# Hybrid attention, memory cross-attention and gated feed-forward transformer block

A Trainium2 kernel in Tile, and a series of changes to it. Each change is traced through the code, then its result is given.

The kernel normalizes 512 tokens of width 2048 and projects them. It then runs compressed, selected and windowed attention heads beside gated linear attention, adds cross-attention to a memory, and ends in a gated feed-forward layer. The fp32 operands of the large products are split into a high and a low F32R part, and `mm3` accumulates three matmuls per product in PSUM; the feed-forward layers use seven products of combined blocks instead of eight. Generators in `flows` interleave small steps with the projections, one `flows.tick` at a time, and `flows.marks` releases DMAs that form weight sums in DRAM. The gate and up products run in 11 passes of two `phase` calls, where `extra` hangs more work on chosen `kp` values. Data dependencies and slot releases are tracked by the framework, and `tc.issue_after` and `tc.add_manual_dep` add chosen orderings.

## The inputs

The reference program's inputs, by name, type and shape:

~~~text
x: float32 [1, 512, 2048]
mem: float32 [1, 256, 2048]
g_mix: float32 [1, 2048]
w_in: float32 [1, 2048, 5672]
b_nsa_gate: float32 [1, 24]
g_q: float32 [1, 128]
g_kc: float32 [1, 128]
g_ks: float32 [1, 128]
g_kw: float32 [1, 128]
pe_k: float32 [1, 32, 128]
pe_v: float32 [1, 32, 128]
w_ck1: float32 [1, 4096, 256]
w_ck2: float32 [1, 256, 128]
w_cv1: float32 [1, 4096, 256]
w_cv2: float32 [1, 256, 128]
g_nsa_out: float32 [1, 128]
w_gk2: float32 [1, 16, 512]
b_gk: float32 [1, 512]
g_gla_out: float32 [1, 256]
w_out: float32 [1, 2048, 2048]
g_cross: float32 [1, 2048]
g_mem: float32 [1, 2048]
w_cq: float32 [1, 2048, 512]
w_ck: float32 [1, 2048, 512]
w_cv: float32 [1, 2048, 512]
g_cq: float32 [1, 128]
g_ck: float32 [1, 128]
w_co: float32 [1, 512, 2048]
g_ffn: float32 [1, 2048]
w_gu: float32 [1, 2048, 11264]
w_down: float32 [1, 5632, 2048]
~~~

## The kernel

This version passes the check below. Parts that the changes do not touch are left out, as marked.

~~~python
import math
from contextlib import ExitStack
import numpy as np
import concourse.bass as bass
import concourse.tile as tile
from concourse import mybir
from concourse._compat import with_exitstack
F32 = mybir.dt.float32
F32R = mybir.dt.float32r
U32 = mybir.dt.uint32
AF = mybir.ActivationFunctionType
OP = mybir.AluOpType
AX = mybir.AxisListType
T = 512
D = 2048
KT = D // 128
MEM = 256
NT = T // 128
D_FF = 5632
NF = D_FF // 128
KP = KT // 2
NB = D_FF // 512
AHEAD = 150
EVICT = 170
NK = NF // 2
NH = 8
GH = 4
GATE_NORM = 16.0
EPS = 1e-6
HEAD_SCALE = 128.0 ** -0.5
LEVELS = (64, 32, 16, 8, 4, 2, 1)
UM = {s: 128 + 128 * n for n, s in enumerate(LEVELS)}
POFF = (0, 128, 384, 768)
PTB = 1
MIX_ORDER = (0, 1, 4, 5, 2, 3, 8, 9, 10, 11, 12, 6, 13, 14, 15, 7)
IN_ORDER = (1, 2, 8, 3, 9, 4, 10, 5, 11, 6, 12, 7, 13)
TOFF = (0, 512, 896, 1152)
W_SUM, W_NORM, W_LEVEL = 3, 2, 2
LAG = 3
SUMS = ((80, 190, 16), (222, 268, 4), (298, 311, 2), (323, 388, 10))
LATE_SUMS = 12
SV = {}
_n = 0
for _name, _w in (("g_mix", 16), ("g_cross", 16), ("g_mem", 16), ("g_ffn", 16), ("g_q", 1), ("g_kc", 1),
                  ("g_ks", 1), ("g_kw", 1), ("g_nsa", 1), ("g_gla", 2), ("b_gk", 4), ("g_cq", 1), ("g_ck", 1),
                  ("b_gate", 24), ("pe_k", 32), ("pe_v", 32), ("eps", 1), ("one", 1), ("valid", 4)):
    SV[_name] = (_n, _n + _w)
    _n += _w
NSV = _n
@with_exitstack
def hybrid_block(ctx: ExitStack, tc: tile.TileContext, x_t, mem_t, sv, cmat, umask, w_a, w_r67, w_v, w_vg, w_v3,
                 w_vsw, w_gk2, w_c1, w_c2, w_out, w_cq, w_ck, w_cv, w_co, w_gu, w_down, y_t):
    nc = tc.nc
    V, S, G, PE = nc.vector, nc.scalar, nc.gpsimd, nc.tensor
    const = ctx.enter_context(tc.tile_pool(name="const", bufs=1))
    held = ExitStack()
    pool_b = held.enter_context(tc.tile_pool(name="sbb", bufs=1))
    first = ExitStack()
    pool = first.enter_context(tc.tile_pool(name="sba", bufs=1, side="right"))
    LATE = {"X", "P", "PH", "PL", "Q", "n", "e", "st", "ss", "sm", "mn", "cf"}
    dram = ctx.enter_context(tc.tile_pool(name="dram", bufs=8, space=bass.MemoryType.DRAM))
    psp = ctx.enter_context(tc.tile_pool(name="ps", bufs=1, space=bass.MemoryType.PSUM))
    def sb(shape, tag, bufs, dt=F32):
        return (pool_b if tag in LATE else pool).tile(shape, dt, name=tag, tag=tag, bufs=bufs)
    def small(tag, bufs):
        return sb([128, 32], tag, bufs)
    def triple(tag):
        return small(tag, 2)[:, :3 * NT].rearrange("p (a i) -> p a i", i=NT)
    for tag, n, bufs in (("wh", 1024, 3), ("wl", 1024, 3), ("w", 1024, 2)):
        sb([128, n], tag, bufs, F32 if tag == "w" else F32R)
    def bank(tag):
        return psp.tile([128, 512], F32, name=tag, tag=tag, bufs={"mm": 3, "s": 2, "t": 2, "o": 1}[tag])
    BUFS = {"X": 32, "KV": 12, "M": 4, "Q": 4, "st": 4, "e": 2, "q1": 2, "n": 3, "on": 3, "rs": 1, "ss": 1}
    def row(tag, dt=F32):
        return sb([128, 512], tag, BUFS[tag], dt)
    last_mm = [None]
    def mm(*args, **kw):
        last_mm[0] = PE.matmul(*args, **kw)
    class Flows:
        def __init__(self):
            self.now, self.live, self.marks = 0, [], []
        def start(self, gen):
            f = [0, gen]
            self.live.append(f)
            self.step(f)
        def step(self, f):
            try:
                f[0] = self.now + next(f[1])
            except StopIteration:
                self.live.remove(f)
        def tick(self):
            self.now += 1
            while self.marks and self.marks[0][0] <= self.now:
                self.marks.pop(0)[1]()
            for f in list(self.live):
                if f[0] <= self.now:
                    self.step(f)
        def until(self, ready):
            while not ready():
                self.tick()
        def drain(self):
            self.until(lambda: not self.live)
    flows = Flows()
    td = [dram.tile([128, 2048], F32, name="td", tag="td", bufs=NK) for kp in range(NK)]
    def add_quarters(j, accumulate):
        dst = [td[i % NK][:, 1024 * (i // NK):1024 * (i // NK) + 1024] for i in (j, j - NK)]
        def go():
            if accumulate:
                i = G.dma_start(dst[0], dst[1] if j >= NK else w_down[1, j], accum_op=OP.add, max_dma_last_dim=2048)
            else:
                i = G.dma_start(dst[0], w_down[0 if j >= NK else 3, j % NK])
            tc.add_manual_dep(i.ins, last_mm[0].ins.name,
                              mybir.DependencyInfo(mybir.DependencyClass.Sync, mybir.DependencyReason.DATA),
                              reason="in its turn")
        return go
    sums = [add_quarters(j, k) for j in range(2 * NK) for k in range(2)]
    for a, b, n in SUMS:
        flows.marks += [(a + i * (b - a) // (2 * n), sums.pop(0)) for i in range(2 * n)]
    def split(hi, lo, src, gain=None):
        if gain is None:
            return S.copy(hi, src), V.tensor_sub(lo, src, hi)
        return (S.activation(hi, src, AF.Copy, scale=gain),
                V.scalar_tensor_tensor(lo, src, gain, hi, op0=OP.mult, op1=OP.subtract))
    last_cast = [None]
    def split_row(src, gain=None, tag="X"):
        pair = row(tag, F32R), row(tag, F32R)
        last_cast[0] = split(*pair, src, gain)[0]
        return pair
    class Weights:
        def __init__(self, src, cols, cut=1024, ahead=400, raws=(), step=1024):
            self.src, self.cols, self.cut, self.step, self.raws, self.parts = src, cols, cut, step, raws, []
            self.done = False
            if ahead:
                with tc.high_priority(offset=ahead):
                    while len(self.parts) * cut < cols:
                        self.load()
# ... lines 137 to 149 left out
        def __call__(self, a, n):
            if a // self.cut == len(self.parts):
                self.load()
            hi, lo = self.parts[a // self.cut]
            c = a % self.cut
            return hi[:, c:c + n], lo[:, c:c + n]
    def mm3(ps, lhs, rhs, start, stop, again=False):
        mm(ps, lhs[0], rhs[0], start=start, stop=False, skip_group_check=again)
        mm(ps, lhs[0], rhs[1], start=False, stop=False, skip_group_check=again)
        mm(ps, lhs[1], rhs[0], start=False, stop=stop, skip_group_check=again)
    def part(pair, a, n):
        return pair[0][:, a:a + n], pair[1][:, a:a + n]
    held_vecs = const.tile([128, 192], F32, name="vecs")
    vecs = held_vecs[:, :NSV]
    ident = const.tile([128, 128], F32, name="ident")
    cm = pool.tile([128, 640], F32, name="cm")
    nc.sync.dma_start(vecs, sv)
    S.preload_act_table_set("natural_log_exp_and_others")
    ones_r = pool.tile([128, 128], F32R, name="ones_r")
    dist, cdist = cm[:, 0:512], cm[:, 512:640]
    def vec(name, i=0, p=slice(0, 128)):
        a = SV[name][0] + i
        return vecs[p, a:a + 1]
    eps, one = vec("eps"), vec("one")
    ones = pool.tile([128, 64], F32, name="ones")
# ... lines 175 to 182 left out
    V.tensor_scalar(gains[:, 0:1], vec("g_q"), -HEAD_SCALE, None, op0=OP.mult)
    V.tensor_scalar(gains[:, 1:2], vec("g_cq"), HEAD_SCALE, None, op0=OP.mult)
    g_q, g_cq = gains[:, 0:1], gains[:, 1:2]
    def inv_rms(dst, src, n, tmp):
        S.activation(dst, src, AF.Ln, bias=eps, scale=1.0 / n)
        S.activation(dst, dst, AF.Exp, scale=-0.5)
        S.activation(tmp, dst, AF.Square)
        V.scalar_tensor_tensor(tmp, src, n * EPS, tmp, op0=OP.add, op1=OP.mult)
        V.tensor_scalar(tmp, tmp, -0.5 / n, 1.5, op0=OP.mult, op1=OP.add)
        V.tensor_mul(dst, dst, tmp)
    def column_sums(sq, cols=T, tag="n", ps="s", wait=1, ahead=0):
        hi, lo = row(tag, F32R)[:, :cols], row(tag, F32R)[:, :cols]
        with tc.high_priority(offset=ahead):
            split(hi, lo, sq)
        yield wait
        ps = bank(ps)[:, :cols]
        mm(ps, ones_r, hi, start=True, stop=False)
        mm(ps, ones_r, lo, start=False, stop=True)
        return ps
    def token_norm(ss, n, cols=T):
        rs = row("rs")[:, :cols]
        ps = yield from column_sums(ss, cols, ahead=200)
        inv_rms(rs, ps, n, row("n")[:, :cols])
        return rs
    def token_norm_col(ss, n, tiles, more=None):
        ps = bank("s")
        for i in range(tiles):
            mm(ps[:, i:i + 1], ss[:, 128 * i:128 * i + 128], one, start=True, stop=more is None)
            if more is not None:
                mm(ps[:, i:i + 1], more[:, 128 * i:128 * i + 128], one, start=False, stop=True)
        rc = const.tile([128, 8], F32, name="rc", tag="rc", bufs=4)[:, :tiles]
        inv_rms(rc, ps[:, :tiles], n, const.tile([128, 32], F32, name="rt", tag="rt", bufs=1)[:, :tiles])
        return rc
    def head_norm(ps, rs, gain, dst, cols=T):
        q1 = row("q1")[:, :cols]
        if len(rs.shape) == 3:
            V.tensor_mul(q1.rearrange("p (a n) -> p a n", a=2), ps.rearrange("p (a n) -> p a n", a=2), rs)
        else:
            V.tensor_mul(q1, ps, rs)
        sq = row("n")[:, :cols]
        S.activation(sq, q1, AF.Square)
        pn = yield from column_sums(sq, cols, wait=W_SUM)
        r, t = row("n")[:, :cols], row("n")[:, :cols]
        inv_rms(r, pn, 128, t)
        if isinstance(dst, tuple):
            V.scalar_tensor_tensor(t, q1, gain, r, op0=OP.mult, op1=OP.mult)
            split(*dst, t)
        else:
            V.scalar_tensor_tensor(dst, q1, gain, r, op0=OP.mult, op1=OP.mult)
    def wide(dt=F32):
        return sb([128, 544], "KS", 4, dt)
    def project(w, src, cols=T, m=128):
        ps = bank("mm")
        for kt in range(len(src)):
            mm3(ps[:m, :cols], w(m * kt, m), src[kt], start=kt == 0, stop=kt == len(src) - 1)
            if kt % (2 * T // cols) == 1:
                flows.tick()
        return ps[:m, :cols]
    def natural(src, lhs, cols, n, before=None, after=None, tags=("mm", "mm", "o", "mm"), fine=False):
        acc = [bank(tags[i]) for i in range(n)]
        for kq in range(4):
            if before:
                before(kq)
            if fine and kq == 0:
                w = Weights(src[kq], 4 * cols, ahead=0, raws=(("P", 2), ("P", 2)), step=512)
            else:
                w = Weights(src[kq], 4 * cols, 1024 // cols * cols, 20 if fine and kq == 1 else 400)
            for k in range(4):
                kt = 4 * kq + k
                for i in range(n):
                    mm3(acc[i][:, :cols], lhs(kt, i), w(cols * k, cols), start=kt == 0, stop=kt == KT - 1)
                    if i % 2:
                        flows.tick()
            if after:
                after(kq)
        return acc
    def natural_end(acc, a, b, r, dst):
        out = []
        for i, t in enumerate(acc):
            d = dst(i)
            out.append(d)
            if isinstance(d, tuple):
                split(*d, t[:, a:b], r[:, i:i + 1])
            else:
                S.activation(d, t[:, a:b], AF.Copy, scale=r[:, i:i + 1])
        return out
    def spill(t):
        d = dram.tile([128, 512], F32, name="spill")
        G.dma_start(d, t)
        return d
# ... lines 273 to 290 left out
    def x_ahead(kq):
        while kq and len(xg) < min(4 * kq + 4, KT):
            load_x(len(xg))
        if kq == 3:
            flows.start(x_norm())
    def x_lhs(kt, i):
        if kt == len(xg):
            load_x(kt)
        return part(xg[kt], 128 * i, 128)
    norm = {}
    def x_norm():
        norm["row"] = yield from token_norm(ss, D)
        norm["col"] = token_norm_col(ss, D, NT)
# ... lines 304 to 317 left out
    gates = pool.tile([128, NT, 24], F32, name="gates")
    def in_tile(n):
        return project(Weights(w_a[n], 2048), xg)
# ... lines 321 to 351 left out
    fold = pool.tile([128, 64], F32, name="fold")
# ... lines 353 to 355 left out
    def steps(t, *dims):
        return type(t)(t.tensor, t.offset, [t.ap[0], *dims])
    def block(j):
        a = 128 * (j // 2) if j % 2 else 256 + 128 * (j // 2)
        return slice(a, a + 128)
# ... lines 361 to 402 left out
        def level(s, ex):
            def v(t):
                return t.rearrange("p (n t s) -> p n t s", t=2, s=s)
            V.tensor_mul(v(ex)[:, :, 0], v(k)[:, :, 0], v(ex)[:, :, 0])
            if s == 256:
                for a, b in ((256, 384), (384, 256)):
                    V.tensor_mul(ex[:, a:a + 128], q[:, b:b + 128], ex[:, a:a + 128])
            else:
                V.tensor_mul(v(ex)[:, :, 1], v(q)[:, :, 0 if s == 128 else 1], v(ex)[:, :, 1])
            return ex
# ... lines 413 to 558 left out
    def short_rows(n):
        us = []
        for kv in range(2):
            ps = in_tile(n + kv)
            u = row("KV")
            V.tensor_mul(u, ps, rs)
            us.append(u)
        return us
# ... lines 567 to 569 left out
    vc = pool.tile([96, 256], F32R, name="vc")
    done = set()
    def finish(gen, name):
        yield from gen
        done.add(name)
    def compressed_keys(acc):
# ... lines 576 to 583 left out
        inv_rms(rk, pn[:, :64], 128, sk)
        V.scalar_tensor_tensor(sk, pk[:, :64], vec("g_kc"), rk, op0=OP.mult, op1=OP.mult)
        for kv in range(2):
            split(*part(keys[0][kv], 0, 32), sk[:, 32 * kv:32 * kv + 32])
    def compressed_values(acc):
        ht = yield from compress_end(acc)
        h3 = row("q1")[:, :384].rearrange("p (m n) -> p m n", m=2)
        for m in range(2):
            V.tensor_copy(h3[:, m].rearrange("p (k r n) -> p k r n", k=2, r=3),
                          ht[:, m].rearrange("p (k n) -> p k n", k=2)[:, :, None, :].to_broadcast([128, 2, 3, 32]))
        yield 1
        pv = bank("t")
        for kv in range(2):
            for m in range(2):
                mm(pv[:96, 128 * kv:128 * kv + 128], h3[:, m, 96 * kv:96 * kv + 96], c2[:, 1, m, :],
                   start=m == 0, stop=m == 1)
        S.copy(vc, pv[:96, :256])
# ... lines 601 to 603 left out
    for b in range(2):
        for kv in range(2):
            pair = compress_blocks(us, "pe_k", 2 * b + kv)
            ps = in_tile(12 + 2 * b + kv)
            keys[b][kv] = (row("KV", F32R), row("KV", F32R)) if b else (wide(F32R), wide(F32R))
            flows.start(finish(head_norm(ps, rs, vec(("g_ks", "g_kw")[b]), part(keys[b][kv], 0 if b else 32, T)),
                               ("k", b, kv)))
            compress_unit(acc, 0, 2 * b + kv, pair)
    flows.start(finish(compressed_keys(acc), "kc"))
    def nsa_head(h, ps):
        kv = h // 4
        slope = 2.0 ** -(h + 1)
        qn = row("Q", F32R), row("Q", F32R)
        split(*qn, ps, g_q)
        sq = row("n")
        S.activation(sq, ps, AF.Square)
        yield W_SUM
        pn = bank("s")
        for i in range(NT):
            mm(pn[:, i:i + 1], sq[:, 128 * i:128 * i + 128], one, start=True, stop=True)
        qs = triple("qs")
        sc, sl, neg = qs[:, 0], qs[:, 1], qs[:, 2]
        V.tensor_mul(neg, pn[:, :NT], rc2)
        inv_rms(sc, neg, 128, sl)
        V.tensor_mul(sc, sc, rc)
        V.reciprocal(sl, sc)
        V.tensor_scalar(sl, sl, slope, None, op0=OP.mult)
        V.tensor_scalar(neg, sc, -1.0, None, op0=OP.mult)
        yield W_NORM
        while not {"kc", ("k", 0, kv), ("k", 1, kv)} <= done or h and ("s", h - 1) not in done:
            yield 1
        sm = triple("sm")
        mn = triple("mn")
        cf = triple("cf")
        def coefficients(b):
            V.reciprocal(cf[:, b, :], sm[:, b, :])
            V.tensor_mul(cf[:, b, :], cf[:, b, :], gates[:, :, 3 * h + b])
        pc, pc3 = sb([128, NT, 32], "pc", 1), sb([128, NT, 3, 32], "pc3", 1)
        def visible(i, s):
            V.scalar_tensor_tensor(pc[:, i], cdist[:, 32 * i:32 * i + 32], sl[:, i:i + 1], s, op0=OP.mult, op1=OP.add)
        def weigh_blocks():
            V.tensor_reduce(mn[:, 0, :], pc, axis=AX.X, op=OP.min)
            V.tensor_sub(pc, mn[:, 0, :][:, :, None].to_broadcast([128, NT, 32]), pc)
            V.tensor_mul(pc, pc, sc[:, :, None].to_broadcast([128, NT, 32]))
            S.activation(pc, pc, AF.Exp)
            V.reduce_sum(sm[:, 0, :], pc, axis=AX.X)
            coefficients(0)
            V.tensor_mul(pc3, pc[:, :, None, :].to_broadcast([128, NT, 3, 32]),
                         cf[:, 0, :][:, :, None, None].to_broadcast([128, NT, 3, 32]))
        ps_ = []
        def scale(b):
            coefficients(1 + b)
            for i in range(NT):
                n = 128 * (i + 1)
                pi = ps_[b][:, POFF[i]:POFF[i] + n]
                V.tensor_scalar(pi, pi, cf[:, 1 + b, i:i + 1], None, op0=OP.mult)
        for b in range(2):
            p = sb([128, 1280], "P", 2)
            ps_.append(p)
            for i in range(NT):
                n = 128 * (i + 1)
                pi = p[:, POFF[i]:POFF[i] + n]
                S.activation(pi, dist[:, 512 - n:], AF.Copy, scale=sl[:, i:i + 1])
                s = bank("s")
                q = part(qn, 128 * i, 128)
                c = 32 if b == 0 and i < 3 else 0
                mm3(s[:, :c + n], q, part(keys[b][kv], 0 if b or c else 32, c + n), start=True, stop=True)
                if c and i == 0:
                    mm3(s[:, 160:192], part(qn, 384, 128), part(keys[0][kv], 0, 32), start=True, stop=True)
                    visible(3, s[:, 160:192])
                if c:
                    visible(i, s[:, :32])
                s = s[:, c:c + n]
                m = mn[:, 1 + b, i:i + 1]
                V.tensor_tensor_reduce(pi, s, pi, scale=1.0, scalar=3e38, op0=OP.add, op1=OP.min, accum_out=m)
                V.tensor_mul(m, m, sc[:, i:i + 1])
                S.activation(pi, pi, AF.Exp, bias=m, scale=neg[:, i:i + 1], accum_out=sm[:, 1 + b, i:i + 1])
                yield 2 if h < NH - 1 else 1
            if b == 0:
                weigh_blocks()
            scale(b)
        done.add(("s", h))
        while "vc" not in done or h and ("a", h - 1) not in done:
            yield 1
        pct = bank("t")
# ... lines 689 to 694 left out
        for b in range(2):
            pt = sb([128, 1280], "PH", PTB, F32R), sb([128, 1280], "PL", PTB, F32R)
            def turn(j):
                n = 128 * (NT - j)
                tp = bank("t")
                for i in range(j, NT):
                    PE.transpose(tp[:, 128 * (i - j):128 * (i - j) + 128],
                                 ps_[b][:, POFF[i] + 128 * j:POFF[i] + 128 * j + 128], ident)
                split(*part(pt, TOFF[j], n), tp[:, :n])
            def weigh(j):
                n = 128 * (NT - j)
                mm3(o[:, 128 * j:], part(vsw[j], 256 * b + 128 * kv, 128), part(pt, TOFF[j], n),
                    start=False, stop=b == 1 and j == NT - 1)
            turn(0)
            yield 2
            if b == 0:
                o = bank("o")
                mm(o, vc[:, 128 * kv:128 * kv + 128], pcs, start=True, stop=False)
            for j in range(1, NT):
                turn(j)
# ... lines 715 to 774 left out
    mem = {"k": [], "v": []}
    def load_mem(kt, hi, lo, raw, squares):
        t = row(raw)
        (nc.sync if squares else G).dma_start(t, mem_t[:, MEM * kt:MEM * kt + 512])
# ... lines 779 to 808 left out
    def mem_norm():
        s = mem["ss"][:, :MEM]
        V.tensor_add(s, s, mem["ss"][:, MEM:])
        yield 1
        mem["col"] = token_norm_col(s, D, 2)
# ... lines 814 to 862 left out
    for m in range(KT):
        ps = begun[m] if m < 2 else project(Weights(w_out[m], 2048), mixp)
        added = V.tensor_add(xs[m], ps, xs[m])
        if m % 2 == 0:
            x1d.append(dram.tile([128, 1024], F32, name="x1", tag="x1", bufs=KP))
# ... lines 868 to 881 left out
    def cross_norm(ss):
        yield 1
        r = token_norm_col(ss, D, NT)
        r2 = const.tile([128, 8], F32, name="rc", tag="rc", bufs=4)[:, :4]
        V.tensor_mul(r2, r, r)
        rc.extend((r, r2))
    flows.start(cross_norm(ss))
    oc = []
    def cross_head(h, ps, wait):
        if wait:
            yield wait
        q = row("Q", F32R), row("Q", F32R)
        split(*q, ps, g_cq)
# ... lines 895 to 944 left out
    pool1 = ctx.enter_context(tc.tile_pool(name="sb1", bufs=1, side="right", reuse_waits="tile"))
    BUFS2 = {"T2": 8, "raw": 3, "qh": 5, "ql": 4, "PA": 16, "PB": 16, "C": 8, "hT": 1}
    COLS2 = {"raw": 2048, "qh": 1024, "ql": 1024, "PB": 1280}
    def sb1(tag, dt=F32):
        return pool1.tile([128, COLS2.get(tag, 512)], dt, name=tag, tag=tag, bufs=BUFS2[tag])
    for tag in ("T2", "raw", "qh", "ql"):
        sb1(tag)
    pool1.tile([128, 24], F32, name="pad")
    done_split = [None]
    def split_cols(raw, a, n):
        hi, lo = sb1("qh", F32R), sb1("ql", F32R)
        done_split[0] = split(hi[:, :n], lo[:, :n], raw[:, a:a + n])
        return hi, lo
    def wide_weights(src, ahead, queue):
        with tc.high_priority(offset=ahead):
            raw = sb1("raw")
            w = []
            for a in (0, 1024):
                queue.dma_start(raw[:, a:a + 1024], src[:, a:a + 1024])
                w.append(split_cols(raw, a, 1024))
        return lambda a, n: part(w[a // 1024], a % 1024, n)
    def behind(splits, h, wait=0):
        with tc.issue_after(splits[0].ins), tc.issue_after(splits[1].ins):
            flows.start(cross_head(h, qs[h], wait))
    def mem_again(n):
        with tc.high_priority(offset=150):
            load_mem(2 * n, row("X", F32R), row("X", F32R), "st", False)
# ... lines 972 to 976 left out
    def value_weights(j):
        with tc.high_priority(offset=150):
            if j % 2 == 0:
                wv.append(sb1("raw"))
            raw, a = wv[j // 2], 1024 * (j % 2)
            nc.sync.dma_start(raw[:, a:a + 1024], w_cv[j // 2, :, a:a + 1024])
            return split_cols(raw, a, 1024)
# ... lines 984 to 1004 left out
    def co_part(ps, w, m, hs):
        for h in hs:
            mm3(ps, part(w, 256 * h + 128 * (m % 2), 128), oc[h], start=h == 0, stop=h == 3)
    both_raw = {}
    def raw_pair(p):
        both_raw[p] = raw = sb1("raw")
        if p < KP:
            nc.sync.dma_start(raw[:, :1024], w_co[p])
        if 0 <= p - LAG < KP:
            nc.sync.dma_start(raw[:, 1024:1536], w_gu[0, p - LAG, :, 1536:2048])
            nc.sync.dma_start(raw[:, 1536:2048], w_gu[0, p - LAG, :, 0:512])
    def co_weights(p, ahead=60):
        with tc.high_priority(offset=ahead):
            raw_pair(p)
            return split_cols(both_raw[p], 0, 1024)
# ... lines 1020 to 1033 left out
    pool2 = ctx.enter_context(tc.tile_pool(name="sb2", bufs=1, reuse_waits="tile"))
    def sb2(tag, dt=F32):
        return pool2.tile([128, COLS2.get(tag, 512)], dt, name=tag, tag=tag, bufs=BUFS2[tag])
# ... lines 1037 to 1051 left out
    ss, ssd = sb2("hT"), dram.tile([128, 512], F32, name="ss", tag="ss", bufs=1)
    combos, x2d = [], []
    def begin_combos(m, x):
        if m % 2 == 0:
            if m < KT - 2:
                t = sb2("PB")
                both = t[:, 0:512], t[:, 512:1024], t
            else:
                both = sb2("C"), sb2("C")
            combos.append(both)
        both = combos[-1]
        S.activation(both[m % 2], x, AF.Copy, scale=vec("g_ffn", m))
        if m % 2:
            first = sb2("PA", F32R), sb2("PA", F32R)
            combos[-1] = [first, None, both]
            if m < KT - 1:
                q = both[2][:, :1024].rearrange("p (a c) -> p a c", a=2)[:, :, :256]
                split(*[t.rearrange("p (a c) -> p a c", a=2) for t in first], q)
            else:
                for i in range(2):
                    split(*part(first, 256 * i, 256), both[i][:, :256])
    def form_sums(kp):
        both = combos[kp][2]
        a, b = [[t[:, 256 * i:256 * i + 256] for i in range(2)] for t in both[:2]]
        s1 = both[2][:, 1024:] if kp < KP - 1 else sb2("C")[:, :256]
        V.tensor_add(s1, a[1], b[1])
        V.tensor_sub(a[1], a[0], a[1])
        V.tensor_sub(a[0], s1, a[0])
        V.tensor_sub(b[0], b[0], a[0])
        rest = sb2("PB", F32R), sb2("PB", F32R)
        combos[kp][1] = rest
        if kp < KP - 1:
            split(*rest, both[2])
        else:
            split(*part(rest, 0, 512), both[0])
            split(*part(rest, 512, 512), both[1])
            split(*part(rest, 1024, 256), s1)
    def factor(kp, a, i):
        return part(combos[kp][a > 1], 256 * (0, 1, 3, 4, 0, 1, 2)[a] + 128 * i, 128)
    def add_tile(m):
        xr = x1[m]
        if m < 4:
            ps = ps4[m]
        else:
            ps = bank("mm")
            co_part(ps, ws[m // 2], m, range(4))
        V.tensor_add(xr, ps, xr)
        if m % 4 == 0:
            x2d.append(dram.tile([128, 2048], F32, name="x2", tag="x2", bufs=4))
        S.dma_start(x2d[-1][:, 512 * (m % 4):512 * (m % 4) + 512], xr)
        begin_combos(m, xr)
        sq = ss if m == 0 else sb2("C")
        S.activation(sq, xr, AF.Square)
        if m == 1:
            G.dma_start(ssd, sq)
        elif m:
            G.dma_start(ssd if m % 2 else ss, sq, accum_op=OP.add)
    kept = [None] * KP
    def weights_1(n, kp):
        raw = sb1("raw")
        nc.sync.dma_start(raw[:, :1536], w_gu[n, kp, :, 512:2048])
        V.tensor_sub(raw[:, 0:1024], raw[:, 0:1024], raw[:, 512:1536])
        a = split_cols(raw, 0, 1024)
        V.tensor_add(raw[:, 1536:2048], raw[:, 0:512], raw[:, 1024:1536])
        kept[kp] = sb1("T2")
        S.copy(kept[kp], raw[:, 1536:2048])
        b = split_cols(raw, 1024, 1024)
        return part(b, 512, 512), part(b, 0, 512), part(a, 0, 512), part(a, 512, 512)
    def weights_2(n, kp):
        raw = sb1("raw")
        nc.sync.dma_start(raw[:, :1024], w_gu[n, kp, :, 0:1024])
        V.tensor_sub(raw[:, 1024:1536], raw[:, 0:512], kept[kp])
        a = split_cols(raw, 0, 1024)
        b = split_cols(raw, 1024, 512)
        return part(a, 0, 512), part(b, 0, 512), part(a, 512, 512)
    def weights_a(kp):
        p = kp + LAG
        with tc.high_priority(offset=60):
            if p >= KP:
                if p not in both_raw:
                    both_raw[p] = raw = sb1("raw")
                    for i in range(2):
                        if kp + i < KP:
                            nc.sync.dma_start(raw[:, 1024 * i:1024 * i + 512], w_gu[0, kp + i, :, 1536:2048])
                            nc.sync.dma_start(raw[:, 1024 * i + 512:1024 * i + 1024], w_gu[0, kp + i, :, 0:512])
                            both_raw[p + i] = raw
                a = split_cols(both_raw[p], 1024 * ((p - KP) % 2), 1024)
            else:
                a = split_cols(both_raw[p], 1024, 1024)
        return part(a, 0, 512), part(a, 512, 512)
    splits_b = {}
    def weights_b(n, kp):
        raw = sb1("raw")
        nc.sync.dma_start(raw[:, :1536], w_gu[n, kp, :, 512:2048])
        V.tensor_sub(raw[:, 0:1024], raw[:, 0:1024], raw[:, 512:1536])
        a = split_cols(raw, 0, 1024)
        V.tensor_add(raw[:, 1536:2048], raw[:, 0:512], raw[:, 1024:1536])
        kept[kp] = sb1("T2")
        S.copy(kept[kp], raw[:, 1536:2048])
        b = split_cols(raw, 1536, 512)
        splits_b[kp] = done_split[0]
        return part(b, 0, 512), part(a, 0, 512), part(a, 512, 512)
    def weights_c(n, kp):
        raw = sb1("raw")
        nc.sync.dma_start(raw[:, :1024], w_gu[n, kp, :, 0:1024])
        V.tensor_sub(raw[:, 0:512], raw[:, 0:512], kept[kp])
        a = split_cols(raw, 0, 1024)
        return part(a, 0, 512), part(a, 512, 512)
    def product(banks, kp, a, w, start, stop, again):
        for i in range(2):
            mm3(banks[i], factor(kp, a, i), w, start=start, stop=stop, again=again)
    PHASE_1 = (4, 0, 5, 3)
    PHASE_2 = (1, 2, 6)
    def phase(load, banks, plan, middle, last, fresh, ahead, extra, fence=()):
        ws = {}
        def weights(kp):
            with tc.high_priority(offset=AHEAD if kp > 1 else ahead), ExitStack() as behind:
                if kp == 2:
                    for i in fence:
                        behind.enter_context(tc.issue_after(i.ins))
                ws[kp] = load(kp)
        for kp in range(2):
            weights(kp)
        for p, a in enumerate(plan):
            for kp in range(2):
                product(banks[p], kp, a, ws[kp][p], fresh and kp == 0, False, not fresh)
        for kp in range(2, KP):
            weights(kp)
            for p in last if kp == KP - 1 else middle:
                product(banks[p], kp, plan[p], ws[kp][p], False, kp == KP - 1, not fresh)
            for go in extra.get(kp, ()):
                go()
    GRP = [range(g, min(g + 2, NB)) for g in range(0, NB, 2)]
    hd = [dram.tile([128, 7 * 512 * len(g)], F32, name="h", tag=f"h{g[0]}", bufs=1) for g in GRP]
    def turn(hs, n, k, tag="s"):
        def go():
            ps = [bank(tag), bank(tag)]
            for f in range(2):
                c = 256 * k + 128 * f
                for i in range(NT):
                    PE.transpose(ps[f][:, 128 * i:128 * i + 128], hs[i][:, c:c + 128], ident)
            e, o, a, b = [sb1("T2") for _ in range(4)]
            S.copy(e, ps[0])
            S.copy(o, ps[1])
            x, y = slice(0, 256), slice(256, 512)
            V.tensor_sub(a[:, x], e[:, y], o[:, y])
            V.tensor_sub(b[:, x], e[:, x], e[:, y])
            V.tensor_sub(a[:, y], a[:, x], e[:, x])
            V.tensor_add(b[:, y], o[:, x], a[:, y])
            d = hd[n // 2].rearrange("q (p c) -> q p c", p=7)
            c = 512 * (n % 2) + 256 * k
            S.dma_start(d[:, 0, c:c + 256], e[:, x])
            for p, t in ((1, o), (3, a), (5, b)):
                S.dma_start(d[:, p:p + 2, c:c + 256], t.rearrange("q (p c) -> q p c", p=2))
        return go
    first_banks = [bank("t"), bank("t")], [bank("s"), bank("s")]
    def first_products(kp, w):
        for i, banks in enumerate(first_banks):
            product(banks, kp, i, w[i], kp == 0, kp == KP - 1, False)
    for p in range(KP):
        if 1 <= p < KP - 1:
            ws.append(co_weights(p + 1))
        if p >= LAG:
            w = weights_a(p - LAG)
        for m in (2 * p, 2 * p + 1):
            add_tile(m)
        if p >= LAG:
            first_products(p - LAG, w)
        if 0 < p < KP - 1:
            form_sums(p - 1)
    for kp in range(KP - LAG, KP):
        first_products(kp, weights_a(kp))
    tw = {(step, kp): dram.tile([128, 1024], F32, name="tw", tag="tw", bufs=8) for kp in range(4) for step in (1, 3)}
    def make_sum(step, kp, accumulate):
        def go():
            src = ((w_down[0, kp], w_down[1, kp]) if step == 1 else (w_down[2, kp], td[kp][:, 1024:]))[accumulate]
            if accumulate:
                i = G.dma_start(tw[step, kp], src, accum_op=OP.add, max_dma_last_dim=2048)
            else:
                i = G.dma_start(tw[step, kp], src)
            tc.add_manual_dep(i.ins, last_mm[0].ins.name,
                              mybir.DependencyInfo(mybir.DependencyClass.Sync, mybir.DependencyReason.DATA),
                              reason="in its turn")
        return go
    assert len(sums) == 2 * LATE_SUMS
    ready_made = sums + [make_sum(*k, accumulate) for k in tw for accumulate in range(2)]
    def two_sums():
        return {kp: [ready_made.pop(0)] for kp in (3, 7) if ready_made}
    rc2 = []
    gate = []
    hs = None
    fence = ()
    for n in range(NB):
        if n == 0:
            b1, bp = first_banks
            u, c11 = [sb2("C") for _ in range(2)], [sb2("C") for _ in range(2)]
            with tc.high_priority(offset=2 * EVICT):
                for i in range(2):
                    fa = S.copy(u[i], b1[i])
                for i in range(2):
                    fv = V.tensor_add(c11[i], u[i], bp[i])
            bu, b2, b3 = [bank("mm"), bank("mm")], [bank("mm"), bank("o")], [bank("t"), bank("t")]
            def last_sums():
                with tc.high_priority(offset=AHEAD):
                    for kp in (KP - 2, KP - 1):
                        with tc.issue_after(splits_b[kp - KP + 3][0].ins), tc.issue_after(splits_b[kp - KP + 3][1].ins):
                            form_sums(kp)
            phase(lambda kp: weights_b(n, kp), (bu, b2, b3), (4, 5, 3), (1, 2, 0), (0, 1, 2), True, 40,
                  {2: [last_sums]}, (fa, fv))
        else:
            b1 = c11 = [bank("mm"), bank("mm")]
            bu = [bank("s"), bank("s")]
            b2 = [bank("t"), bank("t")]
            b3 = [bank("mm"), bank("o")]
            phase(lambda kp: weights_1(n, kp), (bu, b1, b2, b3), PHASE_1, (2, 3, 1, 0), (1, 0, 2, 3), True, AHEAD, two_sums(),
                  fence)
            u = [sb2("C") for _ in range(2)]
        c22 = [sb2("C") for _ in range(2)]
        with tc.high_priority(offset=EVICT):
            for i in range(2):
                if n:
                    fa = S.copy(u[i], b1[i])
                V.tensor_add(u[i], u[i], bu[i])
            for i in range(2):
                V.tensor_add(c22[i], u[i], b2[i])
            for i in range(2):
                fv = V.tensor_add(c22[i], c22[i], b3[i])
        extra = {}
        if hs:
            extra = {2: [turn(hs, n - 1, 0)], 4: [turn(hs, n - 1, 1)], 6: [lambda: gate.append(last_mm[0])]}
            extra.update(two_sums())
        if n == 0:
            def scales():
                ss2 = sb2("C")
                G.dma_start(ss2, ssd)
                rc2.append(token_norm_col(ss, D, NT, ss2))
            phase(lambda kp: weights_c(n, kp), (b2, b3), (2, 6), (0, 1), (0, 1), False, AHEAD, {3: [scales]}, (fv,))
            rc2 = rc2[0]
        else:
            phase(lambda kp: weights_2(n, kp), (b1, b2, b3), PHASE_2, (1, 0, 2), (0, 1, 2), False, AHEAD, extra,
                  (fa, fv))
        g1, g2 = [sb2("C") for _ in range(2)], [sb2("C") for _ in range(2)]
        with tc.high_priority(offset=EVICT):
            for i in range(2):
                fa = S.activation(g1[i], c11[i], AF.Silu, scale=rc2[:, i:i + 1])
            for i in range(2):
                V.tensor_add(g2[i], u[i], b2[i])
            for i in range(2):
                fv = V.tensor_add(u[i], u[i], b3[i])
        fence = fa, fv
        for i in range(2):
            S.activation(g2[i], g2[i], AF.Silu, scale=rc2[:, 2 + i:3 + i])
        for i in range(2):
            V.scalar_tensor_tensor(g1[i], u[i], rc2[:, i:i + 1], g1[i], op0=OP.mult, op1=OP.mult)
        for i in range(2):
            V.scalar_tensor_tensor(g2[i], c22[i], rc2[:, 2 + i:3 + i], g2[i], op0=OP.mult, op1=OP.mult)
        hs = g1 + g2
    STEPS = ((6,), (0, 3), (4, 5), (1, 2))
    quad = [(i, j) for i in range(2) for j in range(2)]
    groups, dw = {}, {}
    SPLIT_AT = {(1, 3): (1, 6)}
    for s in (1, 2, 3):
# ... lines 1314 to 1317 left out
    def split_h(step, g):
        n = 512 * len(GRP[g])
        for a in STEPS[step]:
            hi, lo = sb2("PB", F32R), sb2("PB", F32R)
            split(hi[:, :n], lo[:, :n], h_raw.pop((a, g))[:, :n])
            groups[a, g] = hi, lo
    def load_h(step, g):
        n = 512 * len(GRP[g])
        for a in STEPS[step]:
            raw = h_raw[a, g] = sb2("PB")
            i = G.dma_start(raw[:, :n], hd[g][:, a * n:a * n + n])
            if step == 0 and g in (2, 3):
                tc.add_manual_dep(i.ins, gate[-1].ins.name,
                                  mybir.DependencyInfo(mybir.DependencyClass.Sync, mybir.DependencyReason.DATA),
                                  reason="in its turn")
        if (step, g) not in SPLIT_AT:
            split_h(step, g)
    def late_splits(step, kp):
        for (s, g), at in SPLIT_AT.items():
            if at == (step, kp):
                with tc.issue_after(done_split[0][0].ins), tc.issue_after(done_split[0][1].ins):
                    split_h(s, g)
    def load_w(step, kp):
# ... lines 1341 to 1365 left out
    def down_product(step, r, kp, which):
        a, c = STEPS[step][r], 256 * (kp % 4)
        fresh = (step, r) != (2, 0)
        for x in which:
            i, j = quad[x]
            mm3(banks[r][x], part(groups[a, kp // 4], c + 128 * i, 128), part(dw[step, kp][r], 512 * j, 512),
                start=fresh and kp == 0, stop=kp == NK - 1, again=not fresh)
# ... lines 1373 to 1387 left out
    def store(x, a, b):
        i, j = quad[x]
        c = 1024 * b + 512 * j
        nc.sync.dma_start(y_t[2 * a + i, :, c:c + 512], res[a, b][x])
    def gather(op, a, b, src, x, last=False, halves=False):
        if halves:
            i, j = quad[x]
# ... lines 1395 to 1402 left out
    def gather_all(*steps):
        for s in steps:
            for x in range(4):
                gather(*s[:4], x, *s[4:])
    ADD, SUB = V.tensor_add, V.tensor_sub
    SETS = ("mm", "o", "t", "t"), ("s", "s", "mm", "mm")
# ... lines 1409 to 1465 left out
_OUT = (4, 128, 2048)
def _a_tiles(w):
    k, n = w.shape
    return np.ascontiguousarray(w.reshape(k // 128, 128, n // 128, 128).transpose(2, 1, 0, 3)).reshape(
        n // 128, 128, k)
def _b_group(w):
    return np.ascontiguousarray(w.reshape(4, 4, 128, w.shape[1]).transpose(0, 2, 1, 3)).reshape(4, 128, -1)
# ... lines 1473 to 1512 left out
    def col(v):
        return v.reshape(-1, 128).T
    sv = np.zeros((128, NSV), f)
    def put(name, v):
        s = SV[name]
        sv[:, s[0]:s[1]] = v
# ... lines 1519 to 1528 left out
    def c1(w):
        return np.ascontiguousarray(w.reshape(4, 8, 128, 256).transpose(0, 2, 1, 3)).reshape(4, 128, 2048)
    def c2(w):
        return w.reshape(2, 128, 128).transpose(1, 0, 2)
# ... lines 1533 to 1552 left out
def kernel(**inputs):
# ... lines 1554 to 1557 left out
    args = [nc.dram_tensor(k, v.shape, mybir.dt.from_np(v.dtype), kind="ExternalInput").ap()
            for k, v in arrays.items()]
    args.append(nc.dram_tensor("out_0_dram", _OUT, F32, kind="ExternalOutput").ap())
# ... lines 1561 to 1565 left out
~~~

## The check

Each version is built for the chip and then run in the instruction-level simulator with its race detector on. The run must end, and the outputs must be finite and agree with the reference within bounds. A version can fail by a data race (a PSUM bank conflict among them), a semaphore race, a deadlock, NaN or inf, wrong values, a read of memory that it has not written, or a refusal by the build. The simulator fills memory that was never written with NaN and refuses most reads of bytes that still belong to an earlier tile. Tile gives a tile its slot at its first write; tiles of one tag take their slots in the order in which the code first writes them, while other ready work may be reordered; a deadlock over slots is found when the kernel is built.

## Change 1, to the kernel above

~~~diff
--- before.py
+++ after.py
@@ -37,8 +37,8 @@
 TOFF = (0, 512, 896, 1152)
 W_SUM, W_NORM, W_LEVEL = 3, 2, 2
 LAG = 3
-SUMS = ((80, 190, 16), (222, 268, 4), (298, 311, 2), (323, 388, 10))
-LATE_SUMS = 12
+SUMS = ((80, 190, 16), (222, 268, 4), (298, 388, 14))
+LATE_SUMS = 10
 SV = {}
 _n = 0
 for _name, _w in (("g_mix", 16), ("g_cross", 16), ("g_mem", 16), ("g_ffn", 16), ("g_q", 1), ("g_kc", 1),
@@ -213,7 +213,7 @@
         rc = const.tile([128, 8], F32, name="rc", tag="rc", bufs=4)[:, :tiles]
         inv_rms(rc, ps[:, :tiles], n, const.tile([128, 32], F32, name="rt", tag="rt", bufs=1)[:, :tiles])
         return rc
-    def head_norm(ps, rs, gain, dst, cols=T):
+    def head_norm(ps, rs, gain, dst, cols=T, sums="s"):
         q1 = row("q1")[:, :cols]
         if len(rs.shape) == 3:
             V.tensor_mul(q1.rearrange("p (a n) -> p a n", a=2), ps.rearrange("p (a n) -> p a n", a=2), rs)
@@ -635,6 +635,7 @@
         sm = triple("sm")
         mn = triple("mn")
         cf = triple("cf")
+        most = small("most", 1)
         def coefficients(b):
             V.reciprocal(cf[:, b, :], sm[:, b, :])
             V.tensor_mul(cf[:, b, :], cf[:, b, :], gates[:, :, 3 * h + b])
@@ -1143,8 +1144,10 @@
     def weights_b(n, kp):
         raw = sb1("raw")
         nc.sync.dma_start(raw[:, :1536], w_gu[n, kp, :, 512:2048])
-        V.tensor_sub(raw[:, 0:1024], raw[:, 0:1024], raw[:, 512:1536])
+        with tc.issue_after(last_a[-1][1].ins):
+            V.tensor_sub(raw[:, 0:1024], raw[:, 0:1024], raw[:, 512:1536])
         a = split_cols(raw, 0, 1024)
+        last_a.append(done_split[0])
         V.tensor_add(raw[:, 1536:2048], raw[:, 0:512], raw[:, 1024:1536])
         kept[kp] = sb1("T2")
         S.copy(kept[kp], raw[:, 1536:2048])
@@ -1221,6 +1224,7 @@
             form_sums(p - 1)
     for kp in range(KP - LAG, KP):
         first_products(kp, weights_a(kp))
+    last_a = [done_split[0]]
     tw = {(step, kp): dram.tile([128, 1024], F32, name="tw", tag="tw", bufs=8) for kp in range(4) for step in (1, 3)}
     def make_sum(step, kp, accumulate):
         def go():
@@ -1234,9 +1238,9 @@
                               reason="in its turn")
         return go
     assert len(sums) == 2 * LATE_SUMS
-    ready_made = sums + [make_sum(*k, accumulate) for k in tw for accumulate in range(2)]
-    def two_sums():
-        return {kp: [ready_made.pop(0)] for kp in (3, 7) if ready_made}
+    ready_made = [make_sum(*k, accumulate) for k in tw for accumulate in range(2)]
+    def late_sum():
+        return {kp: [sums.pop(0)] for kp in (3, 5)}
     rc2 = []
     gate = []
     hs = None
@@ -1263,7 +1267,7 @@
             bu = [bank("s"), bank("s")]
             b2 = [bank("t"), bank("t")]
             b3 = [bank("mm"), bank("o")]
-            phase(lambda kp: weights_1(n, kp), (bu, b1, b2, b3), PHASE_1, (2, 3, 1, 0), (1, 0, 2, 3), True, AHEAD, two_sums(),
+            phase(lambda kp: weights_1(n, kp), (bu, b1, b2, b3), PHASE_1, (2, 3, 1, 0), (1, 0, 2, 3), True, AHEAD, late_sum(),
                   fence)
             u = [sb2("C") for _ in range(2)]
         c22 = [sb2("C") for _ in range(2)]
@@ -1279,7 +1283,8 @@
         extra = {}
         if hs:
             extra = {2: [turn(hs, n - 1, 0)], 4: [turn(hs, n - 1, 1)], 6: [lambda: gate.append(last_mm[0])]}
-            extra.update(two_sums())
+            if ready_made:
+                extra[5] = [ready_made.pop(0), ready_made.pop(0)]
         if n == 0:
             def scales():
                 ss2 = sb2("C")
~~~

The change redistributes the `td` and `tw` sums, chains each `tensor_sub` of `weights_b` behind the first split of the preceding weights call through `last_a`, and adds an unused `sums` argument and `most` tile. Two things are to be checked: whether the `last_a` edges form no cycle with `fence` and the `raw`, `qh` and `ql` slots, and whether every closure in `sums` and `ready_made` runs once, in order.

`weights_b` runs for `kp` 0 to 7 of the first pass. Its first `V.tensor_sub` goes behind `last_a[-1][1]`: for `kp` 0 the vector half of the last `weights_a` split, afterwards that of the first split of the previous `kp`. `fence` holds `fa` and `fv`, written before `phase`. Each call takes two `qh` and two `ql` of 5 and 4 slots, so `ql` at `kp` needs those of `kp` - 2, whose products stand earlier. The `raw` of a `weights_b` call is read only inside that call. Every wait points backwards in the code, so no circle can form. `most` is never written and gets no slot.

`SUMS` takes 2 * (16 + 4 + 14) = 68 closures. The last falls at 298 + 27 * 90 // 28 = 384, the kernel's own last mark, and no ticking line changes. The other 20 leave through `late_sum()`, a copy at `kp` 3 and its accumulate at 5, in passes 1 to 10. The 16 in `ready_made` run as pairs at `kp` 5 in passes 1 to 8. The `td[0]` to `td[3]` right halves they read come from closures 44 to 51, all marked. Tracked dependencies order each accumulate after its copy.

Verdict: it passes the check.

Result: the version passed the check.

## Change 2, to the kernel above

~~~diff
--- before.py
+++ after.py
@@ -1100,12 +1100,26 @@
             x2d.append(dram.tile([128, 2048], F32, name="x2", tag="x2", bufs=4))
         S.dma_start(x2d[-1][:, 512 * (m % 4):512 * (m % 4) + 512], xr)
         begin_combos(m, xr)
-        sq = ss if m == 0 else sb2("C")
-        S.activation(sq, xr, AF.Square)
-        if m == 1:
-            G.dma_start(ssd, sq)
-        elif m:
-            G.dma_start(ssd if m % 2 else ss, sq, accum_op=OP.add)
+    squares = {}
+    def load_square(m, gate):
+        t = squares[m] = sb2("C") if m else ss
+        i = G.dma_start(t, x2d[m // 4][:, 512 * (m % 4):512 * (m % 4) + 512])
+        tc.add_manual_dep(i.ins, gate.ins.name,
+                          mybir.DependencyInfo(mybir.DependencyClass.Sync, mybir.DependencyReason.DATA),
+                          reason="in its turn")
+    def add_squares(now, then):
+        def go():
+            with tc.issue_after(done_split[0][0].ins):
+                for m in now:
+                    S.activation(squares[m], squares[m], AF.Square)
+            for m in now:
+                if m == 1:
+                    G.dma_start(ssd, squares[m])
+                elif m:
+                    G.dma_start(ssd if m % 2 else ss, squares[m], accum_op=OP.add)
+            for m in then:
+                load_square(m, last_mm[0])
+        return go
     kept = [None] * KP
     def weights_1(n, kp):
         raw = sb1("raw")
@@ -1219,8 +1233,16 @@
             first_products(p - LAG, w)
         if 0 < p < KP - 1:
             form_sums(p - 1)
+    first_u = [sb2("C") for _ in range(2)], [sb2("C") for _ in range(2)]
     for kp in range(KP - LAG, KP):
         first_products(kp, weights_a(kp))
+        if kp == KP - 3:
+            for m in range(5):
+                load_square(m, last_mm[0])
+        elif kp == KP - 2:
+            add_squares((0, 1, 2), (5, 6))()
+        else:
+            add_squares((3, 4), (7, 8))()
     tw = {(step, kp): dram.tile([128, 1024], F32, name="tw", tag="tw", bufs=8) for kp in range(4) for step in (1, 3)}
     def make_sum(step, kp, accumulate):
         def go():
@@ -1244,7 +1266,7 @@
     for n in range(NB):
         if n == 0:
             b1, bp = first_banks
-            u, c11 = [sb2("C") for _ in range(2)], [sb2("C") for _ in range(2)]
+            u, c11 = first_u
             with tc.high_priority(offset=2 * EVICT):
                 for i in range(2):
                     fa = S.copy(u[i], b1[i])
@@ -1257,13 +1279,19 @@
                         with tc.issue_after(splits_b[kp - KP + 3][0].ins), tc.issue_after(splits_b[kp - KP + 3][1].ins):
                             form_sums(kp)
             phase(lambda kp: weights_b(n, kp), (bu, b2, b3), (4, 5, 3), (1, 2, 0), (0, 1, 2), True, 40,
-                  {2: [last_sums]}, (fa, fv))
+                  {2: [last_sums, add_squares((5, 6), (9, 10))], 3: [add_squares((7, 8), (11, 12))],
+                   4: [add_squares((9, 10), (13, 14))], 5: [add_squares((11, 12), (15,))], 6: [add_squares((13, 14), ())],
+                   7: [add_squares((15,), ())]}, (fa, fv))
+            G.dma_start(ss, ssd, accum_op=OP.add)
         else:
             b1 = c11 = [bank("mm"), bank("mm")]
             bu = [bank("s"), bank("s")]
             b2 = [bank("t"), bank("t")]
             b3 = [bank("mm"), bank("o")]
-            phase(lambda kp: weights_1(n, kp), (bu, b1, b2, b3), PHASE_1, (2, 3, 1, 0), (1, 0, 2, 3), True, AHEAD, two_sums(),
+            extra = two_sums()
+            if n == 1:
+                extra[2] = [scales]
+            phase(lambda kp: weights_1(n, kp), (bu, b1, b2, b3), PHASE_1, (2, 3, 1, 0), (1, 0, 2, 3), True, AHEAD, extra,
                   fence)
             u = [sb2("C") for _ in range(2)]
         c22 = [sb2("C") for _ in range(2)]
@@ -1281,30 +1309,40 @@
             extra = {2: [turn(hs, n - 1, 0)], 4: [turn(hs, n - 1, 1)], 6: [lambda: gate.append(last_mm[0])]}
             extra.update(two_sums())
         if n == 0:
-            def scales():
-                ss2 = sb2("C")
-                G.dma_start(ss2, ssd)
-                rc2.append(token_norm_col(ss, D, NT, ss2))
-            phase(lambda kp: weights_c(n, kp), (b2, b3), (2, 6), (0, 1), (0, 1), False, AHEAD, {3: [scales]}, (fv,))
-            rc2 = rc2[0]
+            phase(lambda kp: weights_c(n, kp), (b2, b3), (2, 6), (0, 1), (0, 1), False, AHEAD,
+                  {}, (fv,))
         else:
             phase(lambda kp: weights_2(n, kp), (b1, b2, b3), PHASE_2, (1, 0, 2), (0, 1, 2), False, AHEAD, extra,
                   (fa, fv))
-        g1, g2 = [sb2("C") for _ in range(2)], [sb2("C") for _ in range(2)]
+        g1 = [sb2("C") for _ in range(2)] if n else c11
+        g2 = [sb2("C") for _ in range(2)]
         with tc.high_priority(offset=EVICT):
-            for i in range(2):
-                fa = S.activation(g1[i], c11[i], AF.Silu, scale=rc2[:, i:i + 1])
+            if n:
+                for i in range(2):
+                    fa = S.activation(g1[i], c11[i], AF.Silu, scale=rc2[0][:, i:i + 1])
             for i in range(2):
                 V.tensor_add(g2[i], u[i], b2[i])
             for i in range(2):
                 fv = V.tensor_add(u[i], u[i], b3[i])
-        fence = fa, fv
-        for i in range(2):
-            S.activation(g2[i], g2[i], AF.Silu, scale=rc2[:, 2 + i:3 + i])
-        for i in range(2):
-            V.scalar_tensor_tensor(g1[i], u[i], rc2[:, i:i + 1], g1[i], op0=OP.mult, op1=OP.mult)
-        for i in range(2):
-            V.scalar_tensor_tensor(g2[i], c22[i], rc2[:, 2 + i:3 + i], g2[i], op0=OP.mult, op1=OP.mult)
+        fence = (fa, fv) if n else (fv,)
+        def gates(u=u, c22=c22, g1=g1, g2=g2, first=n == 0):
+            r = rc2[0]
+            if first:
+                for i in range(2):
+                    S.activation(g1[i], g1[i], AF.Silu, scale=r[:, i:i + 1])
+            for i in range(2):
+                S.activation(g2[i], g2[i], AF.Silu, scale=r[:, 2 + i:3 + i])
+            for i in range(2):
+                V.scalar_tensor_tensor(g1[i], u[i], r[:, i:i + 1], g1[i], op0=OP.mult, op1=OP.mult)
+            for i in range(2):
+                V.scalar_tensor_tensor(g2[i], c22[i], r[:, 2 + i:3 + i], g2[i], op0=OP.mult, op1=OP.mult)
+        if n:
+            gates()
+        else:
+            def scales(gates=gates):
+                with tc.issue_after(last_mm[0].ins):
+                    rc2.append(token_norm_col(ss, D, NT))
+                gates()
         hs = g1 + g2
     STEPS = ((6,), (0, 3), (4, 5), (1, 2))
     quad = [(i, j) for i in range(2) for j in range(2)]
~~~

The change reloads rows from `x2d` to square them before and during the first phase, and defers `scales` and the first pass's `gates` into the next pass. Two things are to be checked: whether `c11` can get its `C` slots before the squares ordered after `fence` release theirs, and whether `token_norm_col` can get an `s` bank while `bu` is live.

`C` has 8 slots, given in first-write order: the two `both` tiles of rows 14 and 15, `squares[1]` to `squares[8]`, `u`, then `c11`. Rows 1 to 4 are squared and freed in the `weights_a` loop. Two `both`, four squares and two `u` fill all eight when `V.tensor_add(c11[i], u[i], bp[i])` needs one more.

Rows 5 and 6 are squared behind the scalar copy `done_split[0][0]` of `kp` 2. That copy reads vector results which `fence` puts behind `fv`, the second `c11` add. Rows 7 and 8 wait for the split of `kp` 3, whose `qh` is first written after that of `kp` 2. `form_sums(kp)`, which frees `both`, follows `splits_b[2]`; `u` is still to be read. Every holder waits for `fv`, so the circle closes. The three `raw` slots stay with `kp` 2, 3 and 4, and `kp` 5 cannot load.

In the next pass `bu` holds both `s` banks. Its reader needs new `u` slots, which wait for `gates`, `rc2` and a third `s` bank: a second circle, met later because the first stops pass 0.

Verdict: it deadlocks.

Result: the version deadlocked.

~~~text
DeadlockException: Deadlock detected!
Tile raw_9594 (needed by I-9595, InstDMACopy from kernel.py::1159) is waiting for a slot of tag 'raw' (without tag= or offset=, a tile's tag is its name) of pool 'sb1' (bufs=3); all of that tag's slots are held by raw_9453, raw_9514, raw_9554.
Tile C_9287 (needed by I-9381, InstTensorTensor from kernel.py::1274) is waiting for a slot of tag 'C' (without tag= or offset=, a tile's tag is its name) of pool 'sb2' (bufs=8); all of that tag's slots are held by C_9248, C_9249, C_9285, C_9286, C_9340, C_9342, C_9367, C_9369.
If the tiles on a line above must be live at the same time, raise bufs= for their tag or give some of them another tag.
  line 1599, in kernel: with tile.TileContext(nc) as tc:
~~~

## Change 3, to the kernel above

~~~diff
--- before.py
+++ after.py
@@ -1100,12 +1100,26 @@
             x2d.append(dram.tile([128, 2048], F32, name="x2", tag="x2", bufs=4))
         S.dma_start(x2d[-1][:, 512 * (m % 4):512 * (m % 4) + 512], xr)
         begin_combos(m, xr)
-        sq = ss if m == 0 else sb2("C")
-        S.activation(sq, xr, AF.Square)
-        if m == 1:
-            G.dma_start(ssd, sq)
-        elif m:
-            G.dma_start(ssd if m % 2 else ss, sq, accum_op=OP.add)
+    squares = {}
+    def load_square(m, gate):
+        t = squares[m] = sb2("C") if m else ss
+        i = G.dma_start(t, x2d[m // 4][:, 512 * (m % 4):512 * (m % 4) + 512])
+        tc.add_manual_dep(i.ins, gate.ins.name,
+                          mybir.DependencyInfo(mybir.DependencyClass.Sync, mybir.DependencyReason.DATA),
+                          reason="in its turn")
+    def add_squares(now, then):
+        def go():
+            with tc.issue_after(done_split[0][0].ins):
+                for m in now:
+                    S.activation(squares[m], squares[m], AF.Square)
+            for m in now:
+                if m == 1:
+                    G.dma_start(ssd, squares[m])
+                elif m:
+                    G.dma_start(ssd if m % 2 else ss, squares[m], accum_op=OP.add)
+            for m in then:
+                load_square(m, last_mm[0])
+        return go
     kept = [None] * KP
     def weights_1(n, kp):
         raw = sb1("raw")
@@ -1221,6 +1235,13 @@
             form_sums(p - 1)
     for kp in range(KP - LAG, KP):
         first_products(kp, weights_a(kp))
+        if kp == KP - 3:
+            for m in range(5):
+                load_square(m, last_mm[0])
+        elif kp == KP - 2:
+            add_squares((0, 1, 2), (5, 6))()
+        else:
+            add_squares((3, 4), (7, 8))()
     tw = {(step, kp): dram.tile([128, 1024], F32, name="tw", tag="tw", bufs=8) for kp in range(4) for step in (1, 3)}
     def make_sum(step, kp, accumulate):
         def go():
@@ -1251,19 +1272,26 @@
                 for i in range(2):
                     fv = V.tensor_add(c11[i], u[i], bp[i])
             bu, b2, b3 = [bank("mm"), bank("mm")], [bank("mm"), bank("o")], [bank("t"), bank("t")]
+            with tc.issue_after(fv.ins):
+                for m in range(5, 9):
+                    load_square(m, last_mm[0])
             def last_sums():
                 with tc.high_priority(offset=AHEAD):
                     for kp in (KP - 2, KP - 1):
                         with tc.issue_after(splits_b[kp - KP + 3][0].ins), tc.issue_after(splits_b[kp - KP + 3][1].ins):
                             form_sums(kp)
             phase(lambda kp: weights_b(n, kp), (bu, b2, b3), (4, 5, 3), (1, 2, 0), (0, 1, 2), True, 40,
-                  {2: [last_sums]}, (fa, fv))
+                  {2: [last_sums, add_squares((5, 6), (9, 10))], 3: [add_squares((7, 8), (11, 12))],
+                   4: [add_squares((9, 10), (13, 14))], 5: [add_squares((11, 12), (15,))], 6: [add_squares((13, 14), ())],
+                   7: [add_squares((15,), ())]}, (fa, fv))
+            G.dma_start(ss, ssd, accum_op=OP.add)
         else:
             b1 = c11 = [bank("mm"), bank("mm")]
             bu = [bank("s"), bank("s")]
             b2 = [bank("t"), bank("t")]
             b3 = [bank("mm"), bank("o")]
-            phase(lambda kp: weights_1(n, kp), (bu, b1, b2, b3), PHASE_1, (2, 3, 1, 0), (1, 0, 2, 3), True, AHEAD, two_sums(),
+            extra = two_sums()
+            phase(lambda kp: weights_1(n, kp), (bu, b1, b2, b3), PHASE_1, (2, 3, 1, 0), (1, 0, 2, 3), True, AHEAD, extra,
                   fence)
             u = [sb2("C") for _ in range(2)]
         c22 = [sb2("C") for _ in range(2)]
@@ -1282,29 +1310,34 @@
             extra.update(two_sums())
         if n == 0:
             def scales():
-                ss2 = sb2("C")
-                G.dma_start(ss2, ssd)
-                rc2.append(token_norm_col(ss, D, NT, ss2))
-            phase(lambda kp: weights_c(n, kp), (b2, b3), (2, 6), (0, 1), (0, 1), False, AHEAD, {3: [scales]}, (fv,))
-            rc2 = rc2[0]
+                with tc.issue_after(last_mm[0].ins):
+                    rc2.append(token_norm_col(ss, D, NT))
+            phase(lambda kp: weights_c(n, kp), (b2, b3), (2, 6), (0, 1), (0, 1), False, AHEAD,
+                  {7: [scales]}, (fv,))
         else:
             phase(lambda kp: weights_2(n, kp), (b1, b2, b3), PHASE_2, (1, 0, 2), (0, 1, 2), False, AHEAD, extra,
                   (fa, fv))
-        g1, g2 = [sb2("C") for _ in range(2)], [sb2("C") for _ in range(2)]
+        g1 = [sb2("C") for _ in range(2)] if n else c11
+        g2 = [sb2("C") for _ in range(2)]
         with tc.high_priority(offset=EVICT):
-            for i in range(2):
-                fa = S.activation(g1[i], c11[i], AF.Silu, scale=rc2[:, i:i + 1])
+            if n:
+                for i in range(2):
+                    fa = S.activation(g1[i], c11[i], AF.Silu, scale=rc2[0][:, i:i + 1])
             for i in range(2):
                 V.tensor_add(g2[i], u[i], b2[i])
             for i in range(2):
                 fv = V.tensor_add(u[i], u[i], b3[i])
-        fence = fa, fv
+        fence = (fa, fv) if n else (fv,)
+        r = rc2[0]
+        if n == 0:
+            for i in range(2):
+                S.activation(g1[i], g1[i], AF.Silu, scale=r[:, i:i + 1])
         for i in range(2):
-            S.activation(g2[i], g2[i], AF.Silu, scale=rc2[:, 2 + i:3 + i])
+            S.activation(g2[i], g2[i], AF.Silu, scale=r[:, 2 + i:3 + i])
         for i in range(2):
-            V.scalar_tensor_tensor(g1[i], u[i], rc2[:, i:i + 1], g1[i], op0=OP.mult, op1=OP.mult)
+            V.scalar_tensor_tensor(g1[i], u[i], r[:, i:i + 1], g1[i], op0=OP.mult, op1=OP.mult)
         for i in range(2):
-            V.scalar_tensor_tensor(g2[i], c22[i], rc2[:, 2 + i:3 + i], g2[i], op0=OP.mult, op1=OP.mult)
+            V.scalar_tensor_tensor(g2[i], c22[i], r[:, 2 + i:3 + i], g2[i], op0=OP.mult, op1=OP.mult)
         hs = g1 + g2
     STEPS = ((6,), (0, 3), (4, 5), (1, 2))
     quad = [(i, j) for i in range(2) for j in range(2)]
~~~

The change reloads rows from `x2d` to square them before and during the first phase, loading rows 5 to 8 in two places, and runs `scales` at `kp` 7 of the following phase. Two things are to be checked: whether the eight `C` slots serve `squares`, `u`, `c11` and `form_sums` in first-write order without a wait cycle, and whether `ss` holds all sixteen squares once each when `scales` reads it.

First writes give `C` in this order: two `both` tiles, rows 1 to 4, a first load of rows 5 to 8, `u`, `c11`, a second load of 5 to 8, `s1`, rows 9 to 15. Rows 1 to 4 are squared and freed in the `weights_a` loop. The first load of 5 to 8 has no reader, since the second replaces `squares[m]`, so it is freed once written. `both`, `u` and `c11` make six of eight, and `fv` runs. Rows 5 and 6 fill the rest. Their squares at `kp` 2 make room for 7 and 8, whose squares at `kp` 3 make room for `s1`, and `form_sums` then frees `both`. Those splits need `fv` and products of `kp` 0 and 1, nothing later.

Row 0 is squared inside `ss`. The `now` tuples run (0, 1, 2), (3, 4), then pairs up to (15,), naming each row once. Even rows accumulate into `ss`, odd ones into `ssd`, which row 1 starts by copy. `G.dma_start(ss, ssd, accum_op=OP.add)` joins them before `scales` is written, and tracked dependencies make each DMA into `ss` or `ssd` wait for the one before into the same tile.

Verdict: it passes the check.

Result: the version passed the check.
